# Low-rank gate projection of the decay step moved from fp32 matmuls to a three-term float32r product, with its operand splits, staging buffer and semaphores

A Trainium2 kernel in raw Bass, reviewed for correctness before it was run.

## The reference

~~~python
import math
import jax, jax.numpy as jnp
from jax import lax
import numpy as np
D_MODEL = 1024
BATCH = 1
SEQ = 512
DEPTH = 1
DEC_BATCH = 8
DEC_SEQ = 8
PAST_LEN = 4096
PAGE_SIZE = 128
GLA_HEADS = 4
GLA_DK = (D_MODEL // 2) // GLA_HEADS
GLA_DV = D_MODEL // GLA_HEADS
GLA_GATE_RANK = 16
GLA_TAU = 16.0
HGRN_EXPAND = 128
HGRN_HEADS = D_MODEL // HGRN_EXPAND
HGRN_DV = D_MODEL // HGRN_HEADS
LB_FLOOR = 1e-20
D_FF = ((8 * D_MODEL // 3 + 255) // 256) * 256
CHUNK = 64
EPS = 1e-6
SPLIT_SIZES = (
    GLA_HEADS * GLA_DK,
    GLA_HEADS * GLA_DK,
    GLA_HEADS * GLA_DV,
    GLA_HEADS * GLA_DV,
    GLA_GATE_RANK,
    HGRN_HEADS * HGRN_EXPAND,
    HGRN_HEADS * HGRN_EXPAND,
    HGRN_HEADS * HGRN_DV,
    HGRN_HEADS * HGRN_DV,
    D_MODEL,
    D_MODEL,
)
D_IN = sum(SPLIT_SIZES)
kernel_name = "gla_hgrn2_parallel_decoder_step"
def rms_norm(x, w):
    xf = x.astype(jnp.float32)
    y = xf * lax.rsqrt(jnp.mean(xf * xf, axis=-1, keepdims=True) + EPS)
    return (y * w.astype(jnp.float32)).astype(x.dtype)
def chunked_gated_linear(q, k, v, log_a, s0):
    B, L, H, dk = q.shape
    dv = v.shape[-1]
    c = math.gcd(L, CHUNK)
    n = L // c
    def to_chunks(t):
        return t.astype(jnp.float32).reshape(B, n, c, H, t.shape[-1]).transpose(1, 0, 3, 2, 4)
    causal = jnp.tril(jnp.ones((c, c), dtype=bool))[None, None, :, :, None]
    def step(S, inp):
        qc, kc, vc, gc = inp
        b = jnp.cumsum(gc, axis=2)
        o_inter = jnp.einsum('bhtk,bhkv->bhtv', qc * jnp.exp(b), S)
        diff = b[:, :, :, None, :] - b[:, :, None, :, :]
        decay = jnp.where(causal, jnp.exp(jnp.where(causal, diff, 0.0)), 0.0)
        scores = jnp.einsum('bhtk,bhsk,bhtsk->bhts', qc, kc, decay)
        o = o_inter + jnp.einsum('bhts,bhsv->bhtv', scores, vc)
        b_last = b[:, :, -1:, :]
        S_new = jnp.exp(b_last[:, :, 0, :])[..., None] * S + jnp.einsum(
            'bhsk,bhsv->bhkv', kc * jnp.exp(b_last - b), vc)
        return S_new, o
    S_fin, o = lax.scan(step, s0.astype(jnp.float32),
                        (to_chunks(q), to_chunks(k), to_chunks(v), to_chunks(log_a)))
    o = o.transpose(1, 0, 3, 2, 4).reshape(B, L, H, dv)
    return o, S_fin
def head_norm_gate(o, w, gate):
    y = o * lax.rsqrt(jnp.mean(o * o, axis=-1, keepdims=True) + EPS) * w.astype(jnp.float32)
    B, L, H, d = o.shape
    g = jax.nn.silu(gate.astype(jnp.float32)).reshape(B, L, H, d)
    return (y * g).reshape(B, L, H * d)
def token_mix(h, w_in_l, w_lr2_l, b_lr_l, gla_onorm_l, log_lb_l, log1m_lb_l,
              hgrn_onorm_l, w_out_l, s_gla, s_hg):
    B, L, _ = h.shape
    split_points = [int(p) for p in np.cumsum(SPLIT_SIZES)[:-1]]
    proj = h @ w_in_l
    (gq, gk, gv, gg, glr, hq, hf, hi, hg, ga, gb) = jnp.split(proj, split_points, axis=-1)
    q = gq.reshape(B, L, GLA_HEADS, GLA_DK) * (GLA_DK ** -0.5)
    k = gk.reshape(B, L, GLA_HEADS, GLA_DK)
    v = gv.reshape(B, L, GLA_HEADS, GLA_DV)
    log_a = jax.nn.log_sigmoid((glr @ w_lr2_l + b_lr_l).astype(jnp.float32)) / GLA_TAU
    log_a = log_a.reshape(B, L, GLA_HEADS, GLA_DK)
    o_gla, s_gla_new = chunked_gated_linear(q, k, v, log_a, s_gla)
    o_gla = head_norm_gate(o_gla, gla_onorm_l, gg)
    z = hf.astype(jnp.float32)
    log_f = jnp.logaddexp(log_lb_l, log1m_lb_l + jax.nn.log_sigmoid(z))
    key = jnp.exp(log1m_lb_l + jax.nn.log_sigmoid(-z))
    q2 = hq.reshape(B, L, HGRN_HEADS, HGRN_EXPAND)
    k2 = key.reshape(B, L, HGRN_HEADS, HGRN_EXPAND)
    lf = log_f.reshape(B, L, HGRN_HEADS, HGRN_EXPAND)
    v2 = hi.reshape(B, L, HGRN_HEADS, HGRN_DV)
    o_hg, s_hg_new = chunked_gated_linear(q2, k2, v2, lf, s_hg)
    o_hg = head_norm_gate(o_hg, hgrn_onorm_l, hg)
    merged = (jax.nn.sigmoid(ga.astype(jnp.float32)) * o_gla
              + jax.nn.sigmoid(gb.astype(jnp.float32)) * o_hg).astype(h.dtype)
    return merged @ w_out_l, s_gla_new, s_hg_new
def swiglu(h, w_ffn_in_l, w_ffn_out_l):
    a, u = jnp.split(h @ w_ffn_in_l, 2, axis=-1)
    return (jax.nn.silu(a) * u) @ w_ffn_out_l
def setup_inputs(seed: int = 0) -> dict:
    key = jax.random.key(seed)
    ks = jax.random.split(key, 16)
    f32 = jnp.float32
    nrm = lambda k, s, sc: jax.random.normal(k, s, f32) * sc
    gain = lambda k, s: 1.0 + 0.05 * jax.random.normal(k, s, f32)
    return {
        "x_prompt": nrm(ks[0], (BATCH, SEQ, D_MODEL), 1.0),
        "x_sample": nrm(ks[1], (DEC_BATCH, DEC_SEQ, D_MODEL), 1.0),
        "state_gla": nrm(ks[2], (DEPTH, DEC_BATCH, GLA_HEADS, GLA_DK, GLA_DV), 0.5),
        "state_hgrn": nrm(ks[3], (DEPTH, DEC_BATCH, HGRN_HEADS, HGRN_EXPAND, HGRN_DV), 0.5),
        "norm_mix_pre": gain(ks[4], (DEPTH, D_MODEL)),
        "norm_mix_post": gain(ks[5], (DEPTH, D_MODEL)),
        "norm_ffn_pre": gain(ks[6], (DEPTH, D_MODEL)),
        "norm_ffn_post": gain(ks[7], (DEPTH, D_MODEL)),
        "w_in": nrm(ks[8], (DEPTH, D_MODEL, D_IN), D_MODEL ** -0.5),
        "gla_w_lr2": nrm(ks[9], (DEPTH, GLA_GATE_RANK, GLA_HEADS * GLA_DK), GLA_GATE_RANK ** -0.5),
        "gla_b_lr": nrm(ks[10], (DEPTH, GLA_HEADS * GLA_DK), 0.1),
        "gla_onorm": gain(ks[11], (DEPTH, GLA_DV)),
        "hgrn_lb": nrm(ks[12], (DEPTH, HGRN_HEADS * HGRN_EXPAND), 0.5),
        "hgrn_onorm": gain(ks[13], (DEPTH, HGRN_DV)),
        "w_out": nrm(ks[14], (DEPTH, D_MODEL, D_MODEL), D_MODEL ** -0.5),
        "w_ffn_in": nrm(jax.random.fold_in(ks[15], 0), (DEPTH, D_MODEL, 2 * D_FF), D_MODEL ** -0.5),
        "w_ffn_out": nrm(jax.random.fold_in(ks[15], 1), (DEPTH, D_FF, D_MODEL), D_FF ** -0.5),
    }
def reference(x_prompt, x_sample, state_gla, state_hgrn, norm_mix_pre, norm_mix_post,
              norm_ffn_pre, norm_ffn_post, w_in, gla_w_lr2, gla_b_lr, gla_onorm,
              hgrn_lb, hgrn_onorm, w_out, w_ffn_in, w_ffn_out):
    sm = jax.nn.softmax(hgrn_lb.astype(jnp.float32), axis=0)
    lb = jnp.cumsum(sm, axis=0) - sm[0:1]
    lb = jnp.clip(lb, 0.0, 1.0 - 1e-6)
    log_lb = jnp.log(jnp.maximum(lb, LB_FLOOR))
    log1m_lb = jnp.log1p(-lb)
    B = x_prompt.shape[0]
    zero_gla = jnp.zeros((B, GLA_HEADS, GLA_DK, GLA_DV), jnp.float32)
    zero_hg = jnp.zeros((B, HGRN_HEADS, HGRN_EXPAND, HGRN_DV), jnp.float32)
    xp, xs = x_prompt, x_sample
    gla_p, gla_s, hg_p, hg_s = [], [], [], []
    for l in range(DEPTH):
        def layer(x, s_gla, s_hg):
            m, s_gla_new, s_hg_new = token_mix(
                rms_norm(x, norm_mix_pre[l]), w_in[l], gla_w_lr2[l], gla_b_lr[l],
                gla_onorm[l], log_lb[l], log1m_lb[l], hgrn_onorm[l], w_out[l], s_gla, s_hg)
            h = x + rms_norm(m, norm_mix_post[l])
            f = swiglu(rms_norm(h, norm_ffn_pre[l]), w_ffn_in[l], w_ffn_out[l])
            return h + rms_norm(f, norm_ffn_post[l]), s_gla_new, s_hg_new
        xp, sgp, shp = layer(xp, zero_gla, zero_hg)
        xs, sgs, shs = layer(xs, state_gla[l], state_hgrn[l])
        gla_p.append(sgp); gla_s.append(sgs); hg_p.append(shp); hg_s.append(shs)
    return (xp, xs, jnp.stack(gla_p), jnp.stack(gla_s), jnp.stack(hg_p), jnp.stack(hg_s))
_drawn_inputs = setup_inputs
def setup_inputs(seed=0):
    import zlib
    import numpy as np
    out = dict(_drawn_inputs(seed))
    spreads = {}
    factors = {}
    for name, (base, spread) in spreads.items():
        noise = np.random.default_rng([zlib.crc32(name.encode()), seed]).standard_normal(out[name].shape)
        drawn = base * np.exp(spread * noise) if base else spread * noise
        out[name] = __import__('jax').numpy.asarray(drawn.astype(out[name].dtype))
    for name, factor in factors.items():
        out[name] = (out[name] * factor).astype(out[name].dtype)
    return out
~~~

## The kernel before

This version passed the check below.

Parts that the change does not touch are left out, as marked.

~~~python
from contextlib import ExitStack
import concourse.bass as bass
import concourse.mybir as mybir
ALU = mybir.AluOpType
ACT = mybir.ActivationFunctionType
F32 = mybir.dt.float32
F32R = mybir.dt.float32r
I32 = mybir.dt.int32
P = 128
D = 1024
KT = D // P
TP, NB, SL = 512, 8, 8
TS = NB * SL
T = TP + TS
HT = T // 2
C = 128
NC = TP // C
NT = NC + 1
GH, HH = 4, 8
GR, DVG = 16, 256
FF = 2816
FT = FF // P
EPS = 1e-6
TAU = 16.0
LEVELS = (1, 2, 4, 8, 16, 32, 64)
STRIP = 32
NL = len(LEVELS)
TURNS = [(a, b) for a in range(4) for b in range(4)]
DVE_TURNS = 2
G = GH
ENDS = [0]
for _w in (512, 512, 1024, 1024, GR, 1024, 1024, 1024, 1024, 1024, 1024):
    ENDS.append(ENDS[-1] + _w)
GQ, GK, GV, GG, GLR, HQ, HF, HI, HG, GA, GB = ENDS[:-1]
UNITS = [(HF, 256, 0), (HF, 256, 1), (GK, 128, 0), (GQ, 128, 0), (HQ, 256, 0), (HQ, 256, 1),
# ... lines 36 to 38 left out
NU = len(UNITS)
V0, GATE0 = 6, 10
V_ORDER = (0, 1, 4, 2, 3)
V_BANK = {0: 2, 1: 3, 4: 4, 2: 0, 3: 1}
X_BANK = (0, 4, 2, 0, 6)
X_PARTS = ((0, 0, P), (1, 0, P), (2, 0, HT - 2 * P), (2, HT - 2 * P, P), (3, 0, P), (4, 0, TS))
NX = len(X_PARTS)
FIRST_X = 3
UB = 1 + G * NU
UC = UB + D // P
HALF = D // 2
KPAIRS = FT // 2
ND = 2 * KPAIRS
ORDER = (NC, 0, 1, 2, 3)
OUT_BANK = ((0, 1, 2, 3, 4), (5, 6, 7, 0, 1))
TURN_BANK = (2, 4, 6, 2, 4)
SET = ((6, 7, 2, 3), (0, 1, 4, 5))
F_BANK = {(0, 4): 6, (0, 0): 7, (0, 1): 2, (0, 2): 3, (0, 3): 0, (1, 4): 1, (1, 0): 4, (1, 1): 5, (1, 2): 6, (1, 3): 7}
PRODUCTS = {"p1": ("a11", "u0"), "p2": ("a12", "d0"), "p3": ("a11", "u1"), "p4": ("a12", "d1"),
# ... lines 58 to 60 left out
TURN = ("m1", "m6", "m7", "m5", "m2", "m4", "m3")
PLAIN = 2
PAIR_ORDER = ([(0, "p1"), (0, "p3"), (0, "p2"), (0, "p4"), (1, "p3"), (1, "p4"), (1, "p1"), (1, "p2")]
              + [(0, m) for m in ("p5", "p6", "p7", "p8")] + [(1, m) for m in ("p5", "p7", "p6", "p8")]
              + [(i, m) for i in range(PLAIN, FT) for m in TURN])
PRODUCT_NO = {im: r for r, im in enumerate(PAIR_ORDER)}
BANK = {"p1": 0, "p2": 0, "p3": 1, "p4": 1, "p5": 2, "p6": 2, "p7": 3, "p8": 3, "m1": 0, "m2": 0, "m5": 1, "m3": 1, "m6": 2, "m7": 3, "m4": 3}
STARTS = ("p1", "p3", "p5", "p7", "m1", "m5", "m6", "m7")
FIRST = {(0, "w0"): 1, (0, "w1"): 2, (1, "w1"): 3, (1, "w0"): 4}
GROUPS = ("g0", "g3", "g2", "g1")
GROUP_OF = {"u0": ("w0", 0), "d0": ("w0", 1), "u1": ("w1", 0), "d1": ("w1", 1), "b11": ("g0", 0), "b21": ("g0", 1), "t2": ("g3", 0), "t4": ("g3", 1), "b22": ("g1", 0), "t1": ("g2", 0), "t3": ("g2", 1)}
X_ORDER = ("a11", "a12", "a21", "a22", "s2", "s1", "s3", "s4")
X_PLACE = {"a21": 6, "a11": 0, "a12": 1, "a22": 2, "s1": 3, "s2": 4, "s3": 5, "s4": 6}
# ... lines 74 to 84 left out
GSLOT, GOWNER, SPARE = group_slots()
D_SLOTS = (SPARE, GSLOT[FT - 1, "g2"], GSLOT[FT - 1, "g0"], GSLOT[FT - 1, "g3"])
NRAW, NSPL = 2, 3
NOW = {2: ["decay"], 6: ["level0"], 8: ["level1"], 9: ["level2"],
       10: ["level3"], 11: ["level4"], 12: ["level5"], 13: ["level6"], 15: ["ds0", "ds1"],
       16: ["o0", "o1"], 17: ["o2", "o3"]}
LATE = {0: ["ss0", "ss1"], 1: ["ss2", "ss3"], 3: ["norm1", "norm2"], 4: ["norm0"]}
LAST = {0: ["ss0", "ss1"], 1: ["ss2", "ss3"], 2: ["norm1", "norm2", "norm0"]}
NTAIL = 3
# ... lines 94 to 96 left out
SLOTS = [(j, n) for j in range(G + 1) for n in range(NU if j < G else NTAIL)]
NO, PLACE, USES = {}, {}, [0, 0]
# ... lines 99 to 110 left out
def build(nc, x_prompt, x_sample, state_gla, state_hgrn, norm_mix_pre, norm_mix_post, norm_ffn_pre,
# ... lines 112 to 114 left out
    def sb(name, shape, dt=F32, on=None):
        return (on or keep).enter_context(nc.sbuf_tensor(name, shape, dt))
    def sem(name):
        return keep.enter_context(nc.semaphore(name))
# ... lines 119 to 131 left out
    ps = keep.enter_context(nc.psum_tensor("ps", [P, 8, 512], F32))
    def proj(u):
        return ps[:, 2 * (u % 2):2 * (u % 2) + 2, 0:HT]
    def out_bank(half, c):
        return ps[:, OUT_BANK[half][c], :]
    def slot(j, name):
        first = 4 + 2 * PLACE[j, name][0]
        return ps[:, first:first + 2, :].rearrange("p a b -> p (a b)")
    def halves(ap):
        return ap.rearrange("p (a b) -> p a b", a=2)
    w_raw = [sem(f"w_raw{i}") for i in range(NRAW)]
    w_hi = sem("w_hi")
    w_lo = sem("w_lo")
    low_s = sem("low_s")
    unit_done = sem("unit_done")
    unit_free = sem("unit_free")
    step_done = sem("step_done")
    step_free = [sem("step_free0"), sem("step_free1")]
    small = sem("small")
    consts = sem("consts")
    setup = sem("setup")
    x_in = [sem(f"x_in{c}") for c in range(NT)]
    gain_in = sem("gain_in")
    sum_1 = sem("sum_1")
    gain_row = sem("gain_row")
    squared = sem("squared")
    scaled = sem("scaled")
# ... lines 159 to 218 left out
    def split_hi(u, nk=KT):
        nc.scalar.activation(w_hi_t[:, u % NSPL, 0:nk, :], w_raw_t[:, u % NRAW, 0:nk, :],
                             ACT.Copy).then_inc(w_hi, 1)
    def split_lo(u, nk=KT):
        nc.vector.tensor_tensor(w_lo_t[:, u % NSPL, 0:nk, :], w_raw_t[:, u % NRAW, 0:nk, :],
                                w_hi_t[:, u % NSPL, 0:nk, :].bitcast(F32), ALU.subtract).then_inc(w_lo, 1)
    def unit_passes(u, out, hi, lo, nk=KT, first=True, last=True, ready=None):
        todo = [(w, x, k) for k in range(nk) for w, x in ((w_lo_t, hi), (w_hi_t, lo), (w_hi_t, hi))]
# ... lines 227 to 237 left out
    A = lambda name, shape, dt=F32: sb(name, shape, dt, sa)
    Am = A("Am", [P, NC * 3, C])
    As = A("As", [P, 3, TS])
    O = A("O", [P, 4, T])
    QT = A("QT", [P, 2, 3, T])
    T3, Q = QT[:, 0, :, :], QT[:, 1, :, :]
    Gt = A("Gt", [P, 4, T])
    E2_at = nc.sbuf_base
    E2 = A("E2", [P, 2, T])
    B = A("B", [P, 3, T])
    Z = A("Z", [P, 3, T])
    K_at = nc.sbuf_base
    K = A("K", [P, 3, T])
    glr = A("glr", [4 * GR, T])
    wlr4 = A("wlr4", [4 * GR, GH * P])
    mask = A("mask", [P, NL, C // 2])
    k_t_at = nc.sbuf_base
    k_t = A("k_t", [P, NT, 3 * P])
    v_t = A("v_t", [P, NT, 4 * P])
    sp_t = A("sp_t", [P, NC, 4 * P])
    ssg = h_t[:, 0:2, :].rearrange("p a (b v) -> p (a b) v", v=DVG)
    ssh = h_t[:, 2:4, :].rearrange("p a (b h v) -> p (a b) h v", h=2, v=P)
    blr4 = A("blr4", [P, GH])
    ones = A("ones", [P, P])
    ones_r = A("ones_r", [P, P], F32R)
    rowm = A("rowm", [P, 2 * NB])
    tick = A("tick", [1, 1])
# ... lines 265 to 315 left out
    def out_hi(act, u):
        act.wait_ge(w_raw[u % NRAW], loaded(u))
        act.activation(out_w(u, True), rows(w_raw_t[:, u % NRAW, :, :]), ACT.Copy).then_inc(w_hi, 1)
    def out_lo(dve, u):
        dve.wait_ge(w_hi, u + 1)
        dve.tensor_tensor(out_w(u, False), rows(w_raw_t[:, u % NRAW, :, :]), out_w(u, True).bitcast(F32), ALU.subtract).then_inc(w_lo, 1)
    def out_part(pe, u, c, kk, first, last):
        half, kp = divmod(u - UB, KT // 2)
# ... lines 324 to 329 left out
        return ins
    head_of = (0, 0, 1, 2)
    def state_places(i):
        n, w = (2, DVG) if i < 2 else (4, P)
        return [(4 * g + (2 * i if i < 2 else 0) + a, 512 * g + a * w) for a in range(n) for g in range(2)]
    def ss_rows(i, b):
        first = TS * (i % 2) + 32 * (b // 4)
        return slice(first, first + 32)
    def second(ap, L):
        return ap.rearrange("p (n b) -> p n b", b=2 * L)[:, :, L:2 * L]
    E2_round = nc.alloc_sbuf_tensor_at("E2_round", [P, 2, T], F32R, offset=E2_at)
    K_round = nc.alloc_sbuf_tensor_at("K_round", [P, 3, T], F32R, offset=K_at)
    k_t_round = nc.alloc_sbuf_tensor_at("k_t_round", [P, 3, T], F32R, offset=k_t_at)
    sa.close()
    a32 = sb("a32", [P, FT, T])
    xe_hi = sb("xe_hi", [P, 3, 2 * T], F32R)
    xe_lo = sb("xe_lo", [P, 3, 2 * T], F32R)
    w2_hi = sb("w2_hi", [P, 12, P], F32R)
    w2_lo = sb("w2_lo", [P, 12, P], F32R)
    work = sb("work", [P, 5 * T])
    fa = work[:, 0:2 * T].rearrange("p (a n) -> p a n", a=2)
    fu = work[:, 2 * T:4 * T].rearrange("p (a n) -> p a n", a=2)
    fs = work[:, 4 * T:5 * T]
    part = sb("part", [P, 2, NT])
    blocks = ExitStack()
    block = blocks.enter_context(nc.Block())
    @block.sync
    def _(sp):
        for c in range(NT):
            if c == 3:
                load_unit(sp, 0, win_v[:, :, GLR:GLR + P])
            if c == NC:
                load_unit(sp, 1, win_v[:, :, UNITS[0][0]:UNITS[0][0] + P])
            sp.dma_start(xt[c][0:tok(c), :], xp_v[c] if c < NC else xs_v).then_inc(x_in[c], 16)
        for t, v in ((gain[:, 1, :], hgrn_lb),
                     (onm[:, 0:2], gla_onorm), (onm[:, 2:3], hgrn_onorm), (blr4[:, :], gla_b_lr),
                     *((wlr4[i * GR:(i + 1) * GR, :], gla_w_lr2.rearrange("o r d -> (o r) d")) for i in range(4))):
            sp.dma_start(t, v).then_inc(small, 16)
        for j in range(G):
            for n, (col, width, t) in enumerate(UNITS):
                if j == 0 and n == 0:
                    continue
                u = j * NU + n + 1
                sp.wait_ge(w_lo, u)
                if col == "v":
                    load_values(sp, u, j, t)
                else:
                    first = j * width + col + t * P
                    load_unit(sp, u, win_v[:, :, first:first + P])
        for u in range(UB, UB + 5):
            sp.wait_ge(w_lo, u)
            load_out(sp, u)
    @block.gpsimd
    def _(pool):
# ... lines 384 to 388 left out
        pool.wait_ge(consts, n)
        nc.gpsimd.affine_select(out=ident[:], in_=ident[:], compare_op=ALU.not_equal, fill=1.0, base=0,
                                pattern=[[-1, P]], channel_multiplier=1).then_inc(consts, 1)
        n += 1
        nc.gpsimd.tensor_copy(ones_r[:, :], ones[:, :]).then_inc(consts, 1)
        n += 1
        pool.wait_ge(w_raw[0], loaded(0))
        nc.gpsimd.tensor_copy(w_hi_t[:, 0, :, :], w_raw_t[:, 0, :, :]).then_inc(w_hi, 1)
        pool.wait_ge(w_hi, 1)
        nc.gpsimd.tensor_tensor(w_hi_t[:, 0, :, GR:2 * GR], w_raw_t[:, 0, :, 0:GR], w_hi_t[:, 0, :, 0:GR].bitcast(F32),
                                ALU.subtract).then_inc(low_s, 1)
        pool.wait_ge(low_s, 1)
        nc.gpsimd.tensor_copy(w_hi_t[:, 0, :, 2 * GR:4 * GR], w_hi_t[:, 0, :, 0:2 * GR].bitcast(F32)).then_inc(w_lo, 2)
        pool.wait_ge(w_raw[1], loaded(1))
        nc.gpsimd.tensor_copy(w_hi_t[:, 1, :, :], w_raw_t[:, 1, :, :]).then_inc(w_hi, 1)
        pool.wait_ge(w_hi, 2)
        nc.gpsimd.tensor_tensor(w_lo_t[:, 1, :, :], w_raw_t[:, 1, :, :], w_hi_t[:, 1, :, :].bitcast(F32), ALU.subtract).then_inc(w_lo, 1)
        pool.wait_ge(consts, n)
        for i, L in enumerate(LEVELS):
            m = mask[:, i, :].rearrange("p (a r) -> p a r", r=L)
            nc.gpsimd.affine_select(out=m, in_=m, compare_op=ALU.is_ge, fill=0.0, base=0,
                                    pattern=[[-2 * L, C // 2 // L], [0, L]], channel_multiplier=1).then_inc(consts, 1)
            n += 1
            pool.wait_ge(consts, n)
            nc.gpsimd.affine_select(out=m, in_=m, compare_op=ALU.is_ge, fill=0.0, base=L - 1,
# ... lines 414 to 422 left out
        pool.wait_ge(consts, n)
        nc.gpsimd.tensor_tensor(rowm[:, 0:NB], rowm[:, 0:NB], rowm[:, NB:2 * NB], ALU.add).then_inc(consts, 1)
        n += 1
        for t in (Am[:], As[:]):
            nc.gpsimd.memset(t, 0.0).then_inc(consts, 1)
            n += 1
        assert n == CONSTS, n
# ... lines 430 to 434 left out
        def store_states(j):
# ... lines 436 to 443 left out
            if in_parts(j):
                pool.wait_ge(sq_hi, j + 1)
                for h in (1, 2):
                    nc.gpsimd.tensor_tensor(square_part(j, h, False), norm_rows(j)[h - 1], square_part(j, h, True).bitcast(F32),
                                            ALU.subtract).then_inc(sq_lo, 1)
            for i in range(2):
                pool.wait_ge(ss_s, j * 4 + 3 + i)
                pool.dma_start(head(hgrn_v(hgrn_sample), 2 * j + i), ssh[:, :, i, :]).then_inc(st_out, 16)
        def add_squares(j):
            pool.wait_ge(o_sq, j * 4 + 2)
            nc.gpsimd.tensor_tensor(E2[:, 0, :], E2[:, 0, :], E2[:, 1, :], ALU.add).then_inc(sq_sum, 1)
            if in_parts(j):
                pool.wait_ge(sq_sum, summed(j) - 2)
                nc.gpsimd.tensor_copy(square_part(j, 0, True), E2[:, 0, :]).then_inc(sq_sum, 1)
                pool.wait_ge(sq_sum, summed(j) - 1)
                nc.gpsimd.tensor_tensor(square_part(j, 0, False), E2[:, 0, :], square_part(j, 0, True).bitcast(F32),
                                        ALU.subtract).then_inc(sq_sum, 1)
        pool.wait_ge(x_hi_s, NX)
        nc.gpsimd.tensor_copy(x_both[:, :, 0:TS], x_hi[:, :, TP:T].bitcast(F32)).then_inc(both_s, 1)
        pool.wait_ge(x_lo_s, NX)
        nc.gpsimd.tensor_copy(x_both[:, :, TS:P], x_lo[:, :, TP:T].bitcast(F32)).then_inc(both_s, 1)
        pool.wait_ge(w_lo, 8)
        load_states(0)
        for j in range(G - 1):
# ... lines 468 to 472 left out
    def _(act):
# ... lines 474 to 486 left out
        def main_part(i):
            act.wait_ge(turned, X_PARTS[i][0] + 1)
            act.activation(x_hi[:, :, x_cols(i)], x_turned(i), ACT.Copy).then_inc(x_hi_s, 1)
        square_sum(0)
        inverse_root(0, 1)
# ... lines 492 to 497 left out
        main_part(2)
        square_sum(3)
        inverse_root(3, 4)
        act.wait_ge(x_lo_s, FIRST_X)
        main_part(3)
        square_sum(NC)
        inverse_root(NC, NT)
        main_part(4)
        act.wait_ge(w_raw[2 % NRAW], loaded(2))
        act.wait_ge(w_lo, 3)
        split_hi(2)
        main_part(5)
        act.wait_ge(small, 16 * 8)
        act.wait_ge(lb_d, 1)
        act.activation(lb[:, 1, :], lb[:, 1, :], ACT.Exp).then_inc(lb_a, 1)
        act.wait_ge(lb_d, 2)
        act.activation(lb[:, 5, :], lb[:, 5, :], ACT.Ln, scale=-1.0, bias=one_c[:, :]).then_inc(lb_a, 1)
        act.wait_ge(unit_done, 1)
        act.activation(halves(glr[:, :]), glr_out[0:4 * GR], ACT.Copy).then_inc(unit_free, 1)
        def step(j, name):
            act.wait_ge(step_done, NO[j, name] + 1)
            return slot(j, name)
        def freed(ins, j, name):
            ins.then_inc(step_free[PLACE[j, name][0]], 1)
        def evacuate(j, n):
            src = proj(j * NU + n + 1)
            act.wait_ge(unit_done, j * NU + n + 2)
            if n < 2:
                act.activation(halves(Z[:, 1 + n, :]), src, ACT.Copy).then_inc(unit_free, 1)
            elif n == 2:
                act.activation(halves(K[:, 0, :]), src, ACT.Copy).then_inc(unit_free, 1)
            elif n < 6:
                act.activation(halves(Q[:, n - 3, :]), src, ACT.Copy,
                               scale=float(P) ** -0.5 if n == 3 else 1.0).then_inc(unit_free, 1)
            elif n % 2 == 0:
                act.wait_ge(gate_s, j * 4 + (n - GATE0) // 2 + 1)
                act.activation(halves(E2[:, 0, :]), src, ACT.Sigmoid).then_inc(unit_free, 1)
            else:
                act.activation(halves(E2[:, 1, :]), src, ACT.Sigmoid)
                act.activation(halves(Gt[:, (n - GATE0) // 2, :]), src, ACT.Copy).then_inc(unit_free, 1)
                act.drain().then_inc(gate_in, 1)
        def spread(h):
            for b in range(NB):
                ins = act.activation(kblk[h][:, b, :], k_t[:, NC, h * P:(h + 1) * P], ACT.Copy, scale=rowm[:, b:b + 1])
            ins.then_inc(kblk_s, 1)
        def values(j, i):
# ... lines 544 to 548 left out
            if c < NC:
                ins = act.activation(v_t[:, c, :], ps[:, V_BANK[c], :], ACT.Copy)
                if i == 1:
                    ins.then_inc(unit_free, 3)
                if i == NT - 1:
                    ins.then_inc(unit_free, 1)
            else:
                act.activation(v_swap_t[0:TS, :], ps[TS:P, V_BANK[c], :], ACT.Copy)
                act.activation(v_swap_t[TS:P, :], ps[0:TS, V_BANK[c], :], ACT.Copy).then_inc(v_swap, 1)
        def output(j, d):
            freed(act.activation(O[:, d, :], step(j, f"o{d}")[:, 0:T], ACT.Copy), j, f"o{d}")
# ... lines 560 to 585 left out
        def early_hi(k):
            act.activation(x_hi[:, k, 0:TP], merged[:, k, 0:TP], ACT.Copy)
            act.activation(x_both[:, k, 0:TS], merged[:, k, TP:T], ACT.Copy).then_inc(m_hi, 1)
        def keys(j):
            act.wait_ge(l_dve, j + 1)
# ... lines 591 to 598 left out
                act.activation(token_rows(a, b), Q[STRIP * a:STRIP * (a + 1), :, 0:TP].rearrange("p h (c t) -> p h c t", t=C)[:, :, :, STRIP * b:STRIP * (b + 1)], ACT.Copy)
            act.drain().then_inc(k_act, 1)
        for j, n in SLOTS[:G * NU]:
            if j < G:
                u = j * NU + n + 3
                act.wait_ge(w_raw[u % NRAW], loaded(u))
                act.wait_ge(unit_done, u - 2)
                split_hi(u)
                if n == 7 and j > 0:
                    act.wait_ge(merged_s, j + 1)
                if n > 0 and not V0 < n <= GATE0:
                    evacuate(j, n - 1)
                if n == GATE0 - 1:
                    values(j, 0)
                    values(j, 1)
                if n == GATE0:
                    for i in range(2, NT):
                        values(j, i)
            if n == 0 and 0 < j < G:
                evacuate(j - 1, NU - 1)
                act.preload_act_table_set("natural_log_exp_and_others")
            if j < G:
                if n == 3:
                    decays(j)
                if n == 5:
# ... lines 624 to 681 left out
    def _(dve):
        dve.memset(eps_c[:, :], EPS)
        dve.memset(one_c[:, :], 1.0)
        dve.memset(stat[:, :, :], 1.0).then_inc(setup, 1)
        dve.drain().then_inc(unit_free, 1)
        dve.drain().then_inc(step_free[0], 1)
        dve.drain().then_inc(step_free[1], 1)
# ... lines 689 to 695 left out
        def rest_part(i):
            dve.wait_ge(x_hi_s, i + 1)
            dve.tensor_tensor(x_lo[:, :, x_cols(i)], x_turned(i), x_hi[:, :, x_cols(i)].bitcast(F32), ALU.subtract).then_inc(x_lo_s, 1)
        dve.wait_ge(x_in[1], 16)
        dve.drain()
# ... lines 701 to 703 left out
        scale_x(1)
        scale_x(2)
        rest_part(0)
        rest_part(1)
        rest_part(2)
        scale_x(3)
        rest_part(3)
        scale_x(NC)
        rest_part(4)
        rest_part(5)
        dve.wait_ge(w_hi, 3)
        split_lo(2)
        dve.wait_ge(small, 16 * 8)
        dve.tensor_tensor(lb[:, 1, :], gain[:, 1, :], gain[:, 1, :], ALU.subtract).then_inc(lb_d, 1)
        dve.wait_ge(lb_a, 1)
        dve.reciprocal(lb[:, 2, :], lb[:, 1, :])
        dve.drain()
        dve.tensor_tensor(lb[:, 1, :], lb[:, 1, :], lb[:, 2, :], ALU.mult)
        dve.drain()
        dve.tensor_tensor(lb[:, 3, :], lb[:, 1, :], lb[:, 1, :], ALU.subtract)
        dve.drain()
        dve.tensor_scalar(lb[:, 5, :], lb[:, 3, :], 0.0, 1.0 - 1e-6, ALU.max, ALU.min)
        dve.drain()
        dve.tensor_scalar(lb[:, 4, :], lb[:, 5, :], 1e-20, None, ALU.max).then_inc(lb_d, 1)
        dve.wait_ge(lb_a, 2)
        def step(j, name):
            dve.wait_ge(step_done, NO[j, name] + 1)
            return slot(j, name)
        def freed(ins, j, name):
            ins.then_inc(step_free[PLACE[j, name][0]], 1)
        def blocks_of(t, L):
            if L > SL:
                return t[:, :, 0:TP].rearrange("p h (n b) -> p h n b", b=L)
            return t[:, :, :].rearrange("p h (n b) -> p (h n) b", b=L)
        def log_decays(j):
            dve.wait_ge(z_abs, j + 1)
            dve.scalar_tensor_tensor(B[:, :, :], Z[:, :, :], 0.0, T3[:, :, :], ALU.min, ALU.subtract)
            dve.drain()
            if j > 0:
                dve.wait_ge(step_done, NO[j - 1, "norm2"] + 1)
            dve.tensor_tensor(K[:, 1:3, :], B[:, 1:3, :], Z[:, 1:3, :], ALU.subtract).then_inc(l_dve, 1)
        def block_decays(j):
            dve.wait_ge(l2_act, j + 1)
# ... lines 747 to 758 left out
        def level_next(j, i):
            step(j, f"level{i}")
            L = LEVELS[i]
# ... lines 762 to 776 left out
        def level_take(j, i):
# ... lines 778 to 780 left out
            L = LEVELS[i]
# ... lines 782 to 864 left out
        def early_lo(k):
            dve.wait_ge(m_hi, k + 1)
            dve.tensor_tensor(x_lo[:, k, 0:TP], merged[:, k, 0:TP], x_hi[:, k, 0:TP].bitcast(F32), ALU.subtract)
            dve.tensor_tensor(x_both[:, k, TS:P], merged[:, k, TP:T], x_both[:, k, 0:TS].bitcast(F32), ALU.subtract).then_inc(m_lo, 1)
        def gated(j, d):
            dve.wait_ge(o_sq, j * 4 + d + 2)
            dve.tensor_tensor(O[:, d:d + 2, :], O[:, d:d + 2, :], Gt[:, d:d + 2, :], ALU.mult)
            dve.drain()
        for j, n in SLOTS:
            if j < G:
                if n == 7:
                    level_next(j, 0)
                if 8 < n < 8 + NL:
                    level_next(j, n - 8)
                if n == 7 + NL:
                    turn_blocks(j)
                if n == 16:
                    states(j)
                dve.wait_ge(w_hi, j * NU + n + 4)
                split_lo(j * NU + n + 3)
                if n == GATE0:
                    dve.wait_ge(v_swap, j + 1)
                    freed(dve.tensor_tensor(v_t[:, NC, :], ps[:, V_BANK[NC], :], v_swap_t[:, :], ALU.add), j, "v")
                if n == 4:
                    log_decays(j)
                if n == 6:
                    block_decays(j)
                if n == 7:
                    if j == 0:
                        dve.wait_ge(consts, CONSTS)
                    first_take(j)
                if 8 < n < 8 + NL:
                    level_take(j, n - 8)
# ... lines 898 to 947 left out
    def _(pe):
# ... lines 949 to 978 left out
        for _ in range(4):
            nc.tensor.matmul(ps[:, 0, 0:P], ones[:, :], ones[:, :], start=True, stop=True)
        pe.wait_ge(w_lo, 2)
        pe.wait_ge(x_lo_s, FIRST_X)
        low_rank(0)
        turn_x(3)
        pe.wait_ge(x_lo_s, FIRST_X + 1)
        pe.wait_ge(w_lo, 3)
        first_unit(0)
        pe.wait_ge(x_lo_s, NX)
        low_rank(1).then_inc(unit_done, 1)
        first_unit(1).then_inc(unit_done, 1)
        def do_step(j, name):
            s = slot(j, name)
            where, uses = PLACE[j, name]
            pe.wait_ge(step_free[where], uses + 1)
            if name == "decay":
                for q in range(2):
                    m = nc.tensor.matmul(s[:, q * 512:q * 512 + HT], wlr4[2 * GR * q:2 * GR * (q + 1), j * P:(j + 1) * P],
                                         glr[2 * GR * q:2 * GR * (q + 1), q * HT:(q + 1) * HT], start=True, stop=True)
            elif name == "level0":
                pe.wait_ge(lvl, j * (NL + 1) + 1)
                for a in range(3 * NT):
                    c, h = divmod(a, 3)
                    for t in range(0, tok(c), STRIP):
                        cols = slice(c * C + t, c * C + t + STRIP)
                        m = nc.tensor.matmul(s[t:t + STRIP, 2 * a * STRIP:2 * (a + 1) * STRIP], K[:, h, cols], QT[:, :, h, cols], start=True, stop=True)
            elif name[:5] == "level":
                i = int(name[5:])
                L = LEVELS[i]
                pe.wait_ge(lvl, j * (NL + 1) + i + 1)
                for a in range(3 * NC):
# ... lines 1011 to 1090 left out
        def value_unit(j, q):
            u = j * NU + V0 + q + 1
            pe.wait_ge(w_lo, u + 2)
            if q == 0:
                pe.wait_ge(unit_free, u)
                pe.wait_ge(both_s, 2)
            hi, lo = (rows(t[:, u % NSPL, :, :]) for t in (w_hi_t, w_lo_t))
            for i, c in enumerate(V_ORDER):
# ... lines 1099 to 1101 left out
                if q == 0 and i == 3:
                    pe.wait_ge(unit_free, u + 1)
                todo = []
                for kk in range(2):
# ... lines 1106 to 1115 left out
        for j, n in SLOTS:
            if j < G and V0 <= n < GATE0:
                value_unit(j, n - V0)
            elif 0 < j < G or j == 0 and n > 0:
                u = j * NU + n + 1
                pe.wait_ge(unit_free, u)
                pe.wait_ge(w_lo, u + 2)
                unit_passes(u, proj(u), xh, xl).then_inc(unit_done, 1)
            elif j == G and n < 3:
                pe.wait_ge(unit_free, UB)
                pe.wait_ge(m_lo, 2 * n + 2)
                pe.wait_ge(w_lo, UB + n + 2)
                for c in range(NC):
                    for kk in range(2):
# ... lines 1130 to 1262 left out
    LAST = ORDER[-1]
    SIDES = (slice(0, HALF // 2), slice(HALF // 2, HALF))
    f_last = [ps[:, F_BANK[1, LAST], SIDES[0]], ps[:, F_BANK[0, 1], SIDES[1]]]
    XM = TP - HT
    @block.sync
    def _(sp):
# ... lines 1269 to 1277 left out
        for u in range(UB + 5, UC):
            sp.wait_ge(w_lo, u)
            load_out(sp, u)
            if u == UB + 5:
# ... lines 1282 to 1287 left out
        sp.dma_start(g_pre, norm_ffn_pre.partition_broadcast(P).rearrange("p o d -> p (o d)")).then_inc(g_pre_in, 16)
        sp.wait_ge(w_lo, UC)
        load_pair(1, 1, FF + P)
        sp.wait_ge(w_lo, UC + 1)
        load_pair(1, 0, P)
        for i in range(2, FT):
# ... lines 1294 to 1317 left out
    def _(pool):
        pool.wait_ge(unit_done, UB + 3)
        pool.wait_ge(pair_raw[1], 32)
        nc.gpsimd.tensor_copy(group(1, "w1", True), group_raw(1, "w1")).then_inc(pool_hi, 1)
        pool.wait_ge(x_free, 2)
        nc.gpsimd.tensor_copy(group(1, "w0", True), group_raw(1, "w0")).then_inc(pool_hi, 1)
    @block.scalar
    def _(act):
# ... lines 1326 to 1329 left out
        for g in ("w0", "w1"):
            act.activation(group(0, g, True), group_raw(0, g), ACT.Copy).then_inc(plain_hi, 1)
        act.wait_ge(out_done, NT)
        out_hi(act, UB + 7)
        def out_square(half, c):
# ... lines 1335 to 1337 left out
            if c == NC:
                act.activation(low_rows, src[TS:2 * TS, :], ACT.Copy).then_inc(m_low, 1)
                act.wait_ge(m_sum, half + 1)
                src = m_sample[half]
# ... lines 1342 to 1359 left out
        def x_copy(c):
            act.wait_ge(h_turn, c + 1)
            act.activation(mt[:, :, c * P:c * P + tok(c)], turned_tile(c), ACT.Copy).then_inc(x_tok, 1)
        def first_x_hi(x, parts=1):
            act.drain()
            for i in range(parts):
                k = slice(i * 4 // parts, (i + 1) * 4 // parts)
                act.activation(operand(x, True)[:, k, :], x_raw[x][:, k, :], ACT.Copy).then_inc(a_hi, 1)
        def front(i):
            act.wait_ge(product, PRODUCT_NO[i, "m1"] + 1)
            if i >= 2:
                act.wait_ge(act_s, i - 1)
            act.activation(fa[:, i % 2, HT:T], bank(i, "m1"), ACT.Copy).then_inc(m1_s, 1)
        def corner(i):
            act.wait_ge(product, PRODUCT_NO[i, "m2"] + 1)
            act.activation(fa[:, i % 2, 0:HT], bank(i, "m2"), ACT.Copy).then_inc(c11_s, 1)
        def sum_hi(k, x):
            act.wait_ge(s_rest, k)
            act.activation(operand(x, True), sums[x], ACT.Copy).then_inc(xs_hi, 1)
        def group_hi(i, g):
            if reused(i, g):
# ... lines 1381 to 1383 left out
            else:
                act.wait_ge(t_s, 3 * (i - PLAIN) + 3)
            act.activation(group(i, g, True), group_raw(i, g), ACT.Copy).then_inc(g_hi, 1)
        def gate(i):
            act.wait_ge(c21_s, i - PLAIN + 1)
# ... lines 1389 to 1391 left out
        def plain_gate(i):
# ... lines 1393 to 1395 left out
            act.activation(fs[:, 0:HT], bank(i, "p1"), ACT.Silu)
            act.activation(fs[:, HT:T], bank(i, "p5"), ACT.Silu).then_inc(sig_s, 1)
        def h_root(c):
            out_square(1, c)
# ... lines 1400 to 1421 left out
        for x in ("a21", "a22"):
            act.activation(operand(x, True), x_raw[x], ACT.Copy).then_inc(xs_hi, 1)
        sum_hi(1, "s2")
        sum_hi(1, "s1")
# ... lines 1426 to 1442 left out
        def rows_hi(n):
# ... lines 1444 to 1446 left out
            else:
                act.wait_ge(d_done, n - 3)
            act.activation(d_ring(n, True), w_raw_t[:, n % NRAW, :, :], ACT.Copy).then_inc(d_hi, 1)
        def act_hi(n):
            if n < 6:
# ... lines 1452 to 1454 left out
            for kk in range(2):
                k = 2 * (n % KPAIRS) + kk
                if n < KPAIRS:
                    act.wait_ge(act_s, k + 1)
                act.activation(act_tile(n, kk)[:, 0:T], a32[:, k, :], ACT.Copy).then_inc(k_hi, 1)
        group_hi(FT - 1, "g1")
        front(FT - 1)
# ... lines 1462 to 1471 left out
        def squares(half):
            for i, t in enumerate(ORDER if half == 0 else ORDER[:-1]):
# ... lines 1474 to 1479 left out
                else:
                    act.wait_ge(f_done, 4 * half + 1)
                    act.activation(f_two[0:TS, 1, :], src[TS:2 * TS, :], ACT.Copy).then_inc(s_lo, 1)
                    act.wait_ge(s_sum, half + 1)
                    src = f_half[:, t, :] if half == 0 else f_two[:, 0, :]
# ... lines 1485 to 1513 left out
    def _(dve):
        def group_lo(i, g):
# ... lines 1516 to 1519 left out
            dve.tensor_tensor(group(i, g, False), group_raw(i, g), group(i, g, True).bitcast(F32),
                              ALU.subtract).then_inc(first_lo if (i, g) in FIRST else g_lo, 1)
        def weight_sums(i, parts=(0, 1, 2)):
            q = raw_pair(i).rearrange("p u (s k) n -> p (u s) k n", s=2)
            if 0 in parts:
                dve.wait_ge(pair_raw[i % 2], 32 * (i // 2 + 1))
                dve.tensor_tensor(w_sums[:, 0:2, :, :], q[:, 2:4, :, :], q[:, 0:3:2, :, :], ALU.subtract).then_inc(t_s, 1)
                dve.drain()
            if 1 in parts:
                dve.tensor_tensor(w_sums[:, 2, :, :], q[:, 3, :, :], w_sums[:, 0, :, :], ALU.subtract).then_inc(t_s, 1)
                dve.drain()
                dve.tensor_tensor(w_sums[:, 3, :, :], q[:, 1, :, :], w_sums[:, 2, :, :], ALU.subtract).then_inc(t_s, 1)
        def operand_lo(x):
            src = x_raw[x] if x in x_raw else sums[x]
            dve.tensor_tensor(operand(x, False), src, operand(x, True).bitcast(F32), ALU.subtract).then_inc(xs_lo, 1)
        out_lo(dve, UB + 6)
        group_lo(0, "w0")
# ... lines 1537 to 1587 left out
        for i in range(2):
            k = slice(2 * i, 2 * i + 2)
            dve.wait_ge(a_hi, i + 1)
            dve.tensor_tensor(operand("a11", False)[:, k, :], x_raw["a11"][:, k, :], operand("a11", True)[:, k, :].bitcast(F32),
                              ALU.subtract).then_inc(a11_lo if i == 0 else xs_lo, 1)
        normed(3)
        dve.wait_ge(a_hi, 3)
# ... lines 1595 to 1604 left out
        dve.drain()
        x_sum("s2", sums["s1"], ALU.subtract, x_raw["a11"], rest).then_inc(s_rest, 1)
        for k, x in enumerate(("a21", "a22")):
            dve.wait_ge(xs_hi, k + 1)
            operand_lo(x)
        x_sum("s3", x_raw["a11"], ALU.subtract, x_raw["a21"], whole).then_inc(s_rest, 1)
        for k, x in ((3, "s2"), (4, "s1")):
            dve.wait_ge(xs_hi, k)
            operand_lo(x)
        dve.tensor_tensor(sums["s4"], x_raw["a12"], sums["s2"], ALU.subtract).then_inc(s_rest, 1)
        weight_sums(2, (1, 2))
        dve.wait_ge(xs_hi, 5)
# ... lines 1617 to 1624 left out
        def plain_gated(i):
# ... lines 1626 to 1628 left out
            dve.tensor_tensor(a32[:, i, 0:HT], fs[:, 0:HT], bank(i, "p3"), ALU.mult)
            dve.tensor_tensor(a32[:, i, HT:T], fs[:, HT:T], bank(i, "p7"), ALU.mult).then_inc(act_s, 1)
        def upper_sum(i):
            dve.wait_ge(m1_s, i - PLAIN + 1)
            add_up(i, "m6", fu[:, i % 2, 0:HT], fa[:, i % 2, HT:T]).then_inc(u2_s, 1)
        def lower_sum(i):
            dve.drain()
            add_up(i, "m7", fu[:, i % 2, HT:T], fu[:, i % 2, 0:HT]).then_inc(v_s, 1)
        def lower_right(i):
            dve.drain()
            add_up(i, "m5", fu[:, i % 2, HT:T], fu[:, i % 2, HT:T]).then_inc(c22_s, 1)
        def lower_left(i):
            add_up(i, "m4", fa[:, i % 2, HT:T], fu[:, i % 2, 0:HT]).then_inc(c21_s, 1)
        def upper_right(i):
            dve.drain()
# ... lines 1644 to 1878 left out
CONSTS = 7 + 1 + 2 * NL + 3
SETUP = 1
_INS = ["x_prompt", "x_sample", "state_gla", "state_hgrn", "norm_mix_pre", "norm_mix_post", "norm_ffn_pre",
        "norm_ffn_post", "w_in", "gla_w_lr2", "gla_b_lr", "gla_onorm", "hgrn_lb", "hgrn_onorm", "w_out",
        "w_ffn_in", "w_ffn_out"]
_BY_FEATURE = ("norm_mix_pre", "gla_b_lr", "gla_onorm", "hgrn_lb", "hgrn_onorm")
_OUTS = [((1, 512, 1024), "float32"), ((8, 8, 1024), "float32"), ((1, 1, 4, 128, 256), "float32"),
         ((1, 8, 4, 128, 256), "float32"), ((1, 1, 8, 128, 128), "float32"), ((1, 8, 8, 128, 128), "float32")]
def kernel(**inputs):
# ... lines 1888 to 1893 left out
    for name in _INS:
# ... lines 1895 to 1899 left out
        args.append(nc.dram_tensor(f"in_{name}_dram", a.shape, _mybir.dt.from_np(a.dtype), kind="ExternalInput").ap())
    for i, (shape, dtype) in enumerate(_OUTS):
        dt = _mybir.dt.from_np(_np.dtype(dtype))
        args.append(nc.dram_tensor(f"out_{i}_dram", shape, dt, kind="ExternalOutput").ap())
# ... lines 1904 to 1907 left out
~~~

## The change

The change replaces the fp32 decay matmuls by float32r matmuls over 96 contraction rows. The rows pair the rounded activations with the rounded weights, the activation remainder with the rounded weights, and the rounded activations with the weight remainder, so one pass per half keeps nearly fp32 accuracy. The raw weights are staged in the not yet used `K` buffer. ACT does the rounding, and DVE computes the remainders in place.

~~~diff
--- before.py
+++ after.py
@@ -142,8 +142,11 @@
     w_raw = [sem(f"w_raw{i}") for i in range(NRAW)]
     w_hi = sem("w_hi")
     w_lo = sem("w_lo")
     low_s = sem("low_s")
+    glr_hi = sem("glr_hi")
+    wlr_hi = sem("wlr_hi")
+    wlr_lo = sem("wlr_lo")
     unit_done = sem("unit_done")
     unit_free = sem("unit_free")
     step_done = sem("step_done")
     step_free = [sem("step_free0"), sem("step_free1")]
@@ -247,10 +250,10 @@
     B = A("B", [P, 3, T])
     Z = A("Z", [P, 3, T])
     K_at = nc.sbuf_base
     K = A("K", [P, 3, T])
-    glr = A("glr", [4 * GR, T])
-    wlr4 = A("wlr4", [4 * GR, GH * P])
+    glr = A("glr", [6 * GR, T], F32R)
+    wlr = A("wlr", [6 * GR, GH * P], F32R)
     mask = A("mask", [P, NL, C // 2])
     k_t_at = nc.sbuf_base
     k_t = A("k_t", [P, NT, 3 * P])
     v_t = A("v_t", [P, NT, 4 * P])
@@ -338,8 +341,10 @@
     def second(ap, L):
         return ap.rearrange("p (n b) -> p n b", b=2 * L)[:, :, L:2 * L]
     E2_round = nc.alloc_sbuf_tensor_at("E2_round", [P, 2, T], F32R, offset=E2_at)
     K_round = nc.alloc_sbuf_tensor_at("K_round", [P, 3, T], F32R, offset=K_at)
+    wlr_raw = nc.alloc_sbuf_tensor_at("wlr_raw", [6 * GR, GH * P], F32, offset=K_at)
+    second_rows, third_rows = slice(2 * GR, 4 * GR), slice(4 * GR, 6 * GR)
     k_t_round = nc.alloc_sbuf_tensor_at("k_t_round", [P, 3, T], F32R, offset=k_t_at)
     sa.close()
     a32 = sb("a32", [P, FT, T])
     xe_hi = sb("xe_hi", [P, 3, 2 * T], F32R)
@@ -362,9 +367,9 @@
                 load_unit(sp, 1, win_v[:, :, UNITS[0][0]:UNITS[0][0] + P])
             sp.dma_start(xt[c][0:tok(c), :], xp_v[c] if c < NC else xs_v).then_inc(x_in[c], 16)
         for t, v in ((gain[:, 1, :], hgrn_lb),
                      (onm[:, 0:2], gla_onorm), (onm[:, 2:3], hgrn_onorm), (blr4[:, :], gla_b_lr),
-                     *((wlr4[i * GR:(i + 1) * GR, :], gla_w_lr2.rearrange("o r d -> (o r) d")) for i in range(4))):
+                     *((wlr_raw[i * GR:(i + 1) * GR, :], gla_w_lr2.rearrange("o r d -> (o r) d")) for i in range(6))):
             sp.dma_start(t, v).then_inc(small, 16)
         for j in range(G):
             for n, (col, width, t) in enumerate(UNITS):
                 if j == 0 and n == 0:
@@ -397,9 +402,10 @@
         pool.wait_ge(w_hi, 1)
         nc.gpsimd.tensor_tensor(w_hi_t[:, 0, :, GR:2 * GR], w_raw_t[:, 0, :, 0:GR], w_hi_t[:, 0, :, 0:GR].bitcast(F32),
                                 ALU.subtract).then_inc(low_s, 1)
         pool.wait_ge(low_s, 1)
-        nc.gpsimd.tensor_copy(w_hi_t[:, 0, :, 2 * GR:4 * GR], w_hi_t[:, 0, :, 0:2 * GR].bitcast(F32)).then_inc(w_lo, 2)
+        for rows_no in (second_rows, third_rows):
+            nc.gpsimd.tensor_copy(w_hi_t[:, 0, :, rows_no], w_hi_t[:, 0, :, 0:2 * GR].bitcast(F32)).then_inc(w_lo, 1)
         pool.wait_ge(w_raw[1], loaded(1))
         nc.gpsimd.tensor_copy(w_hi_t[:, 1, :, :], w_raw_t[:, 1, :, :]).then_inc(w_hi, 1)
         pool.wait_ge(w_hi, 2)
         nc.gpsimd.tensor_tensor(w_lo_t[:, 1, :, :], w_raw_t[:, 1, :, :], w_hi_t[:, 1, :, :].bitcast(F32), ALU.subtract).then_inc(w_lo, 1)
@@ -506,15 +512,15 @@
         act.wait_ge(w_raw[2 % NRAW], loaded(2))
         act.wait_ge(w_lo, 3)
         split_hi(2)
         main_part(5)
-        act.wait_ge(small, 16 * 8)
+        act.wait_ge(small, 16 * 10)
         act.wait_ge(lb_d, 1)
         act.activation(lb[:, 1, :], lb[:, 1, :], ACT.Exp).then_inc(lb_a, 1)
         act.wait_ge(lb_d, 2)
         act.activation(lb[:, 5, :], lb[:, 5, :], ACT.Ln, scale=-1.0, bias=one_c[:, :]).then_inc(lb_a, 1)
         act.wait_ge(unit_done, 1)
-        act.activation(halves(glr[:, :]), glr_out[0:4 * GR], ACT.Copy).then_inc(unit_free, 1)
+        act.activation(halves(glr[:, :]), glr_out[0:6 * GR], ACT.Copy).then_inc(glr_hi, 1)
         def step(j, name):
             act.wait_ge(step_done, NO[j, name] + 1)
             return slot(j, name)
         def freed(ins, j, name):
@@ -524,8 +530,10 @@
             act.wait_ge(unit_done, j * NU + n + 2)
             if n < 2:
                 act.activation(halves(Z[:, 1 + n, :]), src, ACT.Copy).then_inc(unit_free, 1)
             elif n == 2:
+                if j == 0:
+                    act.wait_ge(wlr_lo, 1)
                 act.activation(halves(K[:, 0, :]), src, ACT.Copy).then_inc(unit_free, 1)
             elif n < 6:
                 act.activation(halves(Q[:, n - 3, :]), src, ACT.Copy,
                                scale=float(P) ** -0.5 if n == 3 else 1.0).then_inc(unit_free, 1)
@@ -607,8 +615,10 @@
                 if n == 7 and j > 0:
                     act.wait_ge(merged_s, j + 1)
                 if n > 0 and not V0 < n <= GATE0:
                     evacuate(j, n - 1)
+                if j == 0 and n == 1:
+                    act.activation(wlr[:, :], wlr_raw[:, :], ACT.Copy).then_inc(wlr_hi, 1)
                 if n == GATE0 - 1:
                     values(j, 0)
                     values(j, 1)
                 if n == GATE0:
@@ -712,9 +722,9 @@
         rest_part(4)
         rest_part(5)
         dve.wait_ge(w_hi, 3)
         split_lo(2)
-        dve.wait_ge(small, 16 * 8)
+        dve.wait_ge(small, 16 * 10)
         dve.tensor_tensor(lb[:, 1, :], gain[:, 1, :], gain[:, 1, :], ALU.subtract).then_inc(lb_d, 1)
         dve.wait_ge(lb_a, 1)
         dve.reciprocal(lb[:, 2, :], lb[:, 1, :])
         dve.drain()
@@ -725,8 +735,10 @@
         dve.tensor_scalar(lb[:, 5, :], lb[:, 3, :], 0.0, 1.0 - 1e-6, ALU.max, ALU.min)
         dve.drain()
         dve.tensor_scalar(lb[:, 4, :], lb[:, 5, :], 1e-20, None, ALU.max).then_inc(lb_d, 1)
         dve.wait_ge(lb_a, 2)
+        dve.wait_ge(glr_hi, 1)
+        dve.tensor_tensor(halves(glr[second_rows, :]), glr_out[second_rows], halves(glr[second_rows, :].bitcast(F32)), ALU.subtract).then_inc(unit_free, 1)
         def step(j, name):
             dve.wait_ge(step_done, NO[j, name] + 1)
             return slot(j, name)
         def freed(ins, j, name):
@@ -881,8 +893,11 @@
                 if n == 16:
                     states(j)
                 dve.wait_ge(w_hi, j * NU + n + 4)
                 split_lo(j * NU + n + 3)
+                if j == 0 and n == 1:
+                    dve.wait_ge(wlr_hi, 1)
+                    dve.tensor_tensor(wlr[third_rows, :], wlr_raw[third_rows, :], wlr[third_rows, :].bitcast(F32), ALU.subtract).then_inc(wlr_lo, 1)
                 if n == GATE0:
                     dve.wait_ge(v_swap, j + 1)
                     freed(dve.tensor_tensor(v_t[:, NC, :], ps[:, V_BANK[NC], :], v_swap_t[:, :], ALU.add), j, "v")
                 if n == 4:
@@ -992,11 +1007,12 @@
             s = slot(j, name)
             where, uses = PLACE[j, name]
             pe.wait_ge(step_free[where], uses + 1)
             if name == "decay":
+                if j == 0:
+                    pe.wait_ge(wlr_lo, 1)
                 for q in range(2):
-                    m = nc.tensor.matmul(s[:, q * 512:q * 512 + HT], wlr4[2 * GR * q:2 * GR * (q + 1), j * P:(j + 1) * P],
-                                         glr[2 * GR * q:2 * GR * (q + 1), q * HT:(q + 1) * HT], start=True, stop=True)
+                    m = nc.tensor.matmul(s[:, q * 512:q * 512 + HT], wlr[:, j * P:(j + 1) * P], glr[:, q * HT:(q + 1) * HT], start=True, stop=True)
             elif name == "level0":
                 pe.wait_ge(lvl, j * (NL + 1) + 1)
                 for a in range(3 * NT):
                     c, h = divmod(a, 3)
~~~

## The check

The check is the build for the chip, then a run in the instruction-level simulator with its race detector on. The run must end, and the outputs must be finite and agree with the reference within bounds. The ways it can end:

A. it passes
B. a data race: two accesses to the same memory (SBUF, PSUM or DRAM) that nothing orders, a PSUM bank conflict among them
C. a semaphore race: a wait that different increments can meet, or an increment or clear that is not ordered with a wait and can change what the wait sees
D. deadlock or hang: instructions wait on each other for ever, whether the build finds the cycle, the simulator stops, or the run times out
E. NaN or inf turns up in an output or on the way
F. wrong values: finite, but they differ from the reference by more than the check allows
G. a read of memory that was never written or still holds another tile's data, or an access out of bounds
H. the build refuses the kernel: no space, an operand or instruction that the hardware rules do not allow, or a check of the builder such as low-precision accumulation
I. the chip stops the program with an error

## The review, before the run

**`unit_free` (least trusted).** PE runs unit `u` after `pe.wait_ge(unit_free, u)`. Before the change, DVE gave one increment at setup (`dve.drain().then_inc(unit_free, 1)`) and ACT gave all the others in program order: first the `glr` copy, then `evacuate(0, 0)`, and so on. Now the second increment comes from DVE, on the remainder `tensor_tensor(halves(glr[second_rows, :]), ...)`. The third still comes from ACT in `evacuate(0, 0)`.

Does anything order those two?
- After the `glr` copy (`glr_hi`), ACT goes straight on. Slot (0,0) waits for `loaded(3)` and `unit_done >= 1`. Slot (0,1) waits for `loaded(4)` and `unit_done >= 2`, then runs `evacuate(0, 0)`.
- `loaded(4)` needs only `w_lo >= 4`. The count is two for unit 0, one for unit 1 and one for `split_lo(2)`. DVE issues `split_lo(2)` before the `lb` work, so it lies ahead of the new subtraction.
- `unit_done >= 2` comes from `first_unit(1)`, which waits for nothing that follows the subtraction.
- The first wait of ACT on DVE work after the subtraction that is visible is `act.wait_ge(wlr_lo, 1)` in `evacuate(0, 2)`, two evacuations late.

So PE's `wait_ge(unit_free, 2)` for unit 2 can be met by {setup, DVE remainder} or by {setup, ACT `evacuate(0, 0)`}. The Trainium skill (architecture page) says that engines run in parallel and synchronise only through semaphores. Expected timing favours DVE, because ACT has two 1024-element splits to do first, but timing is not an order.

**Does it also corrupt memory?** Unit 2 writes banks 0 and 1. `turn_x(3)` writes banks 0 and 1 (`X_BANK[3] = 0`) between `low_rank(0)` and `low_rank(1)`, so `glr_out` probably lives elsewhere, perhaps in banks 4 and 5. In that case the decay step is the first overwriter, and its `pe.wait_ge(wlr_lo, 1)` follows the subtraction in DVE order. Later waits (3, 4, ...) always include the needed ACT evacuation. The result is probably right; what remains is the ambiguous wait.

**`glr`.** ACT writes 96 rows. DVE waits for `glr_hi` and rewrites rows 32–63. PE reads them after `wlr_lo`, which is a later DVE instruction. Safe.

**`wlr`, `wlr_raw`.** There are 4 + 6 = 10 DMAs, and both visible waits ask for `16 * 10`. ACT rounds at slot (0,1), DVE waits for `wlr_hi`, and PE waits for `wlr_lo`. `wlr_raw` takes 2048 bytes per partition and lies inside `K[:, 0, :]` (2304 bytes). The write there waits for `wlr_lo`, and `K[:, 1:3, :]` is disjoint. An earlier hidden user of `K` storage cannot be excluded.

**`w_lo`.** Two Pool copies of +1 replace one +2. The first visible wait is for 2, and unit 1 still brings it to 3. Both copies read columns 0–31 and write disjoint columns. Safe.

**Deadlock.** DVE's new `glr_hi` wait needs `unit_done >= 1`. That needs `x_lo_s >= NX` and `w_lo >= 3`, both earlier. `wlr_hi` at slot (0,1) needs only ACT's `evacuate(0, 0)`. No cycle.

**Shapes and legality.** Row groups start at partitions 32 and 64, and both SBUF inputs of the weight remainder start in the same quadrant. The activation remainder has one PSUM input. The matmul has K = 96, M = 128, N = 288, with both operands float32r and written as float32r. `low_rank` must emit at least 96 rows. The slice `glr_out[0:6 * GR]` and the 128-column load suggest that it emits 128, but its body is not shown.

**Numerics.** The terms are hi·hi + lo·hi + hi·lo. Rows 64–95 of `glr` keep the rounded value and meet `wlr`'s remainder. Only lo·lo is dropped. Fine.

Chances: A 26%, B 9%, C 55%, D 1%, E 1%, F 3%, G 2%, H 2%, I 1%.

Forecast: C

## The result

The version failed with a semaphore race.

~~~text
SemaphoreRace: Activation (I-443) increments semaphore 109:unit_free from 2 to 3 and is not ordered after PE (I-2377)'s wait for it >= 2, which can be met by DVE (I-1283) (incremented it to 2) and also by this update: on hardware the wait may pass after either.
~~~

## The repair

A later version passed the same check. Against the failing version:

~~~diff
--- before.py
+++ after.py
@@ -137,19 +137,19 @@
     def slot(j, name):
         first = 4 + 2 * PLACE[j, name][0]
         return ps[:, first:first + 2, :].rearrange("p a b -> p (a b)")
     def halves(ap):
         return ap.rearrange("p (a b) -> p a b", a=2)
     w_raw = [sem(f"w_raw{i}") for i in range(NRAW)]
     w_hi = sem("w_hi")
     w_lo = sem("w_lo")
     low_s = sem("low_s")
-    glr_hi = sem("glr_hi")
+    glr_lo = sem("glr_lo")
     wlr_hi = sem("wlr_hi")
     wlr_lo = sem("wlr_lo")
     unit_done = sem("unit_done")
     unit_free = sem("unit_free")
     step_done = sem("step_done")
     step_free = [sem("step_free0"), sem("step_free1")]
     small = sem("small")
     consts = sem("consts")
     setup = sem("setup")
@@ -513,19 +513,19 @@
         act.wait_ge(w_lo, 3)
         split_hi(2)
         main_part(5)
         act.wait_ge(small, 16 * 10)
         act.wait_ge(lb_d, 1)
         act.activation(lb[:, 1, :], lb[:, 1, :], ACT.Exp).then_inc(lb_a, 1)
         act.wait_ge(lb_d, 2)
         act.activation(lb[:, 5, :], lb[:, 5, :], ACT.Ln, scale=-1.0, bias=one_c[:, :]).then_inc(lb_a, 1)
         act.wait_ge(unit_done, 1)
-        act.activation(halves(glr[:, :]), glr_out[0:6 * GR], ACT.Copy).then_inc(glr_hi, 1)
+        act.activation(halves(glr[:, :]), glr_out[0:6 * GR], ACT.Copy).then_inc(unit_free, 1)
         def step(j, name):
             act.wait_ge(step_done, NO[j, name] + 1)
             return slot(j, name)
         def freed(ins, j, name):
             ins.then_inc(step_free[PLACE[j, name][0]], 1)
         def evacuate(j, n):
             src = proj(j * NU + n + 1)
             act.wait_ge(unit_done, j * NU + n + 2)
             if n < 2:
@@ -730,20 +730,20 @@
         dve.drain()
         dve.tensor_tensor(lb[:, 1, :], lb[:, 1, :], lb[:, 2, :], ALU.mult)
         dve.drain()
         dve.tensor_tensor(lb[:, 3, :], lb[:, 1, :], lb[:, 1, :], ALU.subtract)
         dve.drain()
         dve.tensor_scalar(lb[:, 5, :], lb[:, 3, :], 0.0, 1.0 - 1e-6, ALU.max, ALU.min)
         dve.drain()
         dve.tensor_scalar(lb[:, 4, :], lb[:, 5, :], 1e-20, None, ALU.max).then_inc(lb_d, 1)
         dve.wait_ge(lb_a, 2)
-        dve.wait_ge(glr_hi, 1)
-        dve.tensor_tensor(halves(glr[second_rows, :]), glr_out[second_rows], halves(glr[second_rows, :].bitcast(F32)), ALU.subtract).then_inc(unit_free, 1)
+        dve.wait_ge(unit_free, 2)
+        dve.tensor_tensor(halves(glr[second_rows, :]), glr_out[second_rows], halves(glr[second_rows, :].bitcast(F32)), ALU.subtract).then_inc(glr_lo, 1)
         def step(j, name):
             dve.wait_ge(step_done, NO[j, name] + 1)
             return slot(j, name)
         def freed(ins, j, name):
             ins.then_inc(step_free[PLACE[j, name][0]], 1)
         def blocks_of(t, L):
             if L > SL:
                 return t[:, :, 0:TP].rearrange("p h (n b) -> p h n b", b=L)
             return t[:, :, :].rearrange("p h (n b) -> p (h n) b", b=L)
@@ -1003,18 +1003,19 @@
         pe.wait_ge(x_lo_s, NX)
         low_rank(1).then_inc(unit_done, 1)
         first_unit(1).then_inc(unit_done, 1)
         def do_step(j, name):
             s = slot(j, name)
             where, uses = PLACE[j, name]
             pe.wait_ge(step_free[where], uses + 1)
             if name == "decay":
                 if j == 0:
+                    pe.wait_ge(glr_lo, 1)
                     pe.wait_ge(wlr_lo, 1)
                 for q in range(2):
                     m = nc.tensor.matmul(s[:, q * 512:q * 512 + HT], wlr[:, j * P:(j + 1) * P], glr[:, q * HT:(q + 1) * HT], start=True, stop=True)
             elif name == "level0":
                 pe.wait_ge(lvl, j * (NL + 1) + 1)
                 for a in range(3 * NT):
                     c, h = divmod(a, 3)
                     for t in range(0, tok(c), STRIP):
                         cols = slice(c * C + t, c * C + t + STRIP)
~~~

## Which parts matter

Each of these was run through the same check:

- only the part of the repair at lines 522 to 522 (from `act.activation(halves(glr[:, :]), glr_out[0:6 * GR], ACT.Copy).then_in`) of the failing version: deadlocked ("DeadlockException: Deadlock detected! / simulate(): machine quiescent with 48 timeline(s) still parked — deadlock: /   core 0 I-1283: parked on SemWait { wait: SyncWait { sync_type: semaphore, id: 105, ant_name: Some("glr_hi"), wait_mode: sem_ge_imm, wait_value: Some(1), wait_reg: None }, receive_overhead_ns: 7 }")
- the repair without its part at lines 1012 to 1012 (from `pe.wait_ge(wlr_lo, 1)`) of the failing version: passed the check

## Why

**The count.** `unit_free` is one semaphore that PE reads as a running total: `pe.wait_ge(unit_free, u)` before unit `u`. In the working version DVE gave the first increment at setup (`dve.drain().then_inc(unit_free, 1)`) and, in the code shown, ACT gave all the others in its own program order. Total 2 therefore always meant that the `glr` copy was done.

The change moved the second increment to DVE. The ACT copy now ends in `.then_inc(glr_hi, 1)`. The DVE subtraction on `glr[second_rows, :]` ends in `.then_inc(unit_free, 1)`. The third increment stays with ACT, in `evacuate(0, 0)`.

In the simulated order:
- DVE at setup takes `unit_free` from 0 to 1.
- The DVE subtraction (I-1283) takes it from 1 to 2.
- ACT's `evacuate(0, 0)`, its first increment in this version (I-443), takes it from 2 to 3.

PE's slot (0,1) has `u = 2`. Its wait for 2 is the only visible one with that value, so I-2377 should be that wait.

**Why ACT is not ordered.** Between the `glr` copy and the increment of `evacuate(0, 0)`, nothing in the code shown makes ACT wait for the subtraction. Slot (0,1) needs `loaded(4)` and `unit_done` at 2.
- The load of unit 4 is issued after `sp.wait_ge(w_lo, u)` with `u = 4`. Two increments from unit 0, one from unit 1 and one from `split_lo(2)` reach that, and `split_lo(2)` precedes the subtraction in DVE order.
- `first_unit(1)` gives `unit_done` its second increment and stands before PE's wait for 2.

So 2 can be reached either by setup plus the subtraction or by setup plus `evacuate(0, 0)`. That is what the message states.

**What the repair does.** The ACT copy again ends in `.then_inc(unit_free, 1)`. DVE waits `dve.wait_ge(unit_free, 2)` and reports on a semaphore of its own, `glr_lo`. Increments 2, 3 and later then come from ACT in program order, so each total has one meaning again. This removes the ambiguity at its source.

The runs of parts settle two points:
- The ACT line alone deadlocks. I-1283 on DVE stays parked on `dve.wait_ge(glr_hi, 1)`, and with that line changed nothing increments `glr_hi`. This is a wait without a giver, not a cycle. The DVE wait has to change together with the ACT line.
- The repair without `pe.wait_ge(glr_lo, 1)` passes. PE already waits for `wlr_lo` before the first decay matmul, and DVE raises that in slot (0,1), after the subtraction in its own order. The extra PE wait is not needed for the check.

Moving DVE's increment from `unit_free` to `glr_lo` was not tried separately. By count, leaving it on `unit_free` would add one increment too many, and PE's totals would run one ahead (not run).

**What has nothing to do with it.** The staging in `wlr_raw`, the split of `w_lo` into two increments, the `16 * 10` waits and the 96-row matmul stay unchanged in the version that passes.

**What is not settled.** The place of `glr_out` in PSUM is in lines left out. Only the first report is shown, so the failing version could hold further findings; the repaired version has none.

## On a chip

Probably only the checker objects. Whichever increment lets PE past its wait for 2, ACT's `glr` copy is already done, since `evacuate(0, 0)` follows it on ACT and the subtraction waits for `glr_hi`; the repaired version lets unit 2 start after that copy without waiting for the subtraction, and it passed with the race detector on. This rests on the code and that run; no run on a chip is shown.

## The review in hindsight

The forecast was right, and the message names the same pair: the review wrote that the wait for 2 "can be met by {setup, DVE remainder} or by {setup, ACT `evacuate(0, 0)`}". The deciding step was to ask what orders the DVE increment before the next ACT one, and to count `w_lo` to 4 with `split_lo(2)` ahead of the subtraction, rather than to accept the likely timing.

One step is inexact: "The first wait of ACT on DVE work after the subtraction that is visible is `act.wait_ge(wlr_lo, 1)` in `evacuate(0, 2)`, two evacuations late." The review used `loaded(4)` but did not go on to `loaded(5)`. ACT's slot (0,2) waits for it before `evacuate(0, 1)`, and that load waits for `w_lo` at 5. The fifth increment is `split_lo(3)`, which DVE issues after the subtraction. Only `evacuate(0, 0)` is therefore unordered. The verdict does not change.

The guess that memory stays intact agrees with the repaired run.

## What to carry to other kernels

When a semaphore is read as a running total, list which engine gives each increment, and treat any increment moved to another engine as a new hazard. For every waited value, check that no other set of increments can reach it first; transitive waits through DMA loads count, likely timing does not. Where another set of increments can reach a waited value first, order the increments or give the second engine's completion its own semaphore, and change every wait on the old one together with its increment, because the ACT line alone deadlocked here.
